# A change to a kernel

A Trainium2 kernel in raw Bass. Each change is traced through the code before it is run; then its result is given, and at the end why.

## The inputs

From the reference program:

~~~python
D_MODEL = 2048
BATCH = 1
SEQ = 128
DEPTH = 1
DEC_BATCH = 1
DEC_SEQ = 512
PAST_LEN = 128
GRID_W = 64
NA_HEADS = 8
NA_HEAD_DIM = 128
NA_WIN_ROWS = 8
NA_WIN_COLS = 16
MLA_HEADS = 8
MLA_NOPE_DIM = 128
MLA_ROPE_DIM = 64
MLA_V_DIM = 128
Q_LORA = 512
KV_LORA = 512
NA_WIDTH = NA_HEADS * NA_HEAD_DIM
MLA_WIDTH = MLA_HEADS * MLA_V_DIM
MIX_WIDTH = NA_WIDTH + MLA_WIDTH
IN_COLS = 3 * NA_WIDTH + Q_LORA + KV_LORA + MLA_ROPE_DIM
D_FF = -(-8 * D_MODEL // (3 * 256)) * 256
ROPE_THETA = 10000.0
LN_EPS = 1e-5
RMS_EPS = 1e-6
ALPHA = (2.0 * DEPTH) ** 0.25
BETA = (8.0 * DEPTH) ** -0.25
Q_BLOCK = 128
NA_SCALE = NA_HEAD_DIM ** -0.5
MLA_SCALE = (MLA_NOPE_DIM + MLA_ROPE_DIM) ** -0.5
kernel_name = "hybrid_natten_mla_dit_step"
_drawn_inputs = setup_inputs
def setup_inputs(seed: int = 0) -> dict:
    key = jax.random.key(seed)
    ks = jax.random.split(key, 32)
    nrm = lambda k, shape, s: jax.random.normal(k, shape, jnp.float32) * s
    return {
        "x_prompt": nrm(ks[0], (BATCH, SEQ, D_MODEL), 1.0),
        "x_sample": nrm(ks[1], (DEC_BATCH, DEC_SEQ, D_MODEL), 1.0),
        "cache_na_k": nrm(ks[2], (DEC_BATCH, DEPTH, PAST_LEN, NA_HEADS, NA_HEAD_DIM), 1.0),
        "cache_na_v": nrm(ks[3], (DEC_BATCH, DEPTH, PAST_LEN, NA_HEADS, NA_HEAD_DIM), 1.0),
        "cache_mla_ckv": nrm(ks[4], (DEC_BATCH, DEPTH, PAST_LEN, KV_LORA), 1.0),
        "cache_mla_krope": nrm(ks[5], (DEC_BATCH, DEPTH, PAST_LEN, MLA_ROPE_DIM), 1.0),
        "c": nrm(ks[6], (DEC_BATCH, D_MODEL), 1.0),
        "c_ctx": nrm(ks[7], (D_MODEL,), 1.0),
        "w_mod": nrm(ks[8], (DEPTH, D_MODEL, 6 * D_MODEL), 0.5 * D_MODEL ** -0.5),
        "b_mod": nrm(ks[9], (DEPTH, 6 * D_MODEL), 0.02),
        "w_in": nrm(ks[10], (DEPTH, D_MODEL, IN_COLS), D_MODEL ** -0.5),
        "q_a_norm": 1.0 + nrm(ks[11], (DEPTH, Q_LORA), 0.02),
        "kv_a_norm": 1.0 + nrm(ks[12], (DEPTH, KV_LORA), 0.02),
        "w_q_b": nrm(ks[13], (DEPTH, Q_LORA, MLA_HEADS * (MLA_NOPE_DIM + MLA_ROPE_DIM)), Q_LORA ** -0.5),
        "w_kv_b": nrm(ks[14], (DEPTH, KV_LORA, MLA_HEADS * (MLA_NOPE_DIM + MLA_V_DIM)), KV_LORA ** -0.5),
        "na_rpb": nrm(ks[15], (DEPTH, NA_HEADS, 2 * NA_WIN_ROWS - 1, 2 * NA_WIN_COLS - 1), 0.1),
        "w_o": nrm(ks[16], (DEPTH, MIX_WIDTH, D_MODEL), BETA * MIX_WIDTH ** -0.5),
        "ln1_g": 1.0 + nrm(ks[17], (DEPTH, D_MODEL), 0.02),
        "ln1_b": nrm(ks[18], (DEPTH, D_MODEL), 0.02),
        "w_gu": nrm(ks[19], (DEPTH, D_MODEL, 2 * D_FF), D_MODEL ** -0.5),
        "w_down": nrm(ks[20], (DEPTH, D_FF, D_MODEL), BETA * D_FF ** -0.5),
        "ln2_g": 1.0 + nrm(ks[21], (DEPTH, D_MODEL), 0.02),
        "ln2_b": nrm(ks[22], (DEPTH, D_MODEL), 0.02),
    }
def setup_inputs(seed=0):
    import zlib
    import numpy as np
    out = dict(_drawn_inputs(seed))
    spreads = {}
    factors = {'cache_na_k': 8.0,
     'cache_na_v': 7.28,
     'cache_mla_ckv': 8.0,
     'cache_mla_krope': 8.0,
     'q_a_norm': 8.0,
     'kv_a_norm': 2.909,
     'w_q_b': 4.693,
     'na_rpb': 64.0,
     'ln1_g': 7.555,
     'ln1_b': 7.64,
     'ln2_g': 7.684,
     'ln2_b': 7.808}
    for name, (base, spread) in spreads.items():
        noise = np.random.default_rng([zlib.crc32(name.encode()), seed]).standard_normal(out[name].shape)
        drawn = base * np.exp(spread * noise) if base else spread * noise
        out[name] = __import__('jax').numpy.asarray(drawn.astype(out[name].dtype))
    for name, factor in factors.items():
        out[name] = (out[name] * factor).astype(out[name].dtype)
    return out
~~~

## The kernel

This version passes the check below. Parts that the changes do not touch are left out, as marked.

~~~python
import concourse.bass as bass
from concourse import mybir
from contextlib import ExitStack
P = 128
D = 2048
KD = D // P
LAT = 512
CTX = 128
T = LAT + CTX
TT = T // P
LT = LAT // P
HT = T // 2
NH = 8
GRID = 64
WR, WC = 8, 16
RPB = (2 * WR - 1) * (2 * WC - 1)
LORA = 512
KL = LORA // P
ROPE = 64
# ... lines 20 to 34 left out
B_QL = B_KVL + 8
B_KR = B_QL + 8
B_QR = B_KR + 1
B_VM = B_QR + 2
B_HEAD = B_VM + 4
B_WO = B_HEAD + NH
B_END = B_WO + 4 * 8
# ... lines 42 to 48 stand in the diff
    if b < 8:
        return [16 + b]
    return [24 + 2 * (b - 8) + x for x in range(2)] if b < 12 else [64 + 2 * (b - 12) + x for x in range(2)]
def stream_order():
    order = [("w", n) for n in range(B_V + 2)]
    m = 0
    for b in range(16):
# ... lines 56 to 61 left out
    for b in range(16):
        if B_KVL + b + 2 < B_QR:
            order.append(("w", B_KVL + b + 2))
        order += [("m", m) for m in lat_mods(b)]
    order += [("w", n) for n in range(B_QR, B_HEAD + 1)] + [("m", 72), ("m", 73), ("w", B_HEAD + 1)]
# ... lines 67 to 81 left out
    earlier = [folds(v) for v in FOLDED[:FOLDED.index(u)] if u < 9 and MOD_BUF[v] == MOD_BUF[u]]
    return max(earlier, default=0)
# ... lines 84 to 108 left out
COLS = GRID // LT
class Chain:
    def __init__(self, engine, sem):
        self.engine, self.sem, self.n, self.i, self.per = engine, sem, 0, None, 0
    def link(self, ins):
        ins.then_inc(self.sem, 1)
        self.n += 1
        self.engine.wait_ge(self.sem, self.n if self.i is None else self.i * self.per + self.n)
# ... lines 117 to 130 left out
def build(nc, wstream, xT, xtok, cond, bmod, rpb, kcT, vc, ckvcT, krcT, lncol, lnrow, latg, bcol, rope, cap, ident, sel,
# ... lines 132 to 135 left out
    PAD = GRID - WC
    rpbpad = nc.dram_tensor("rpbpad", (PAD + NH * RPB + PAD,), f32, kind="Internal").ap()
    tbl = nc.dram_tensor("tbl", (NH, COLS, 2 * WR - 1, 3 * COLS), f32, kind="Internal").ap()
# ... lines 139 to 143 left out
    with ctx:
# ... lines 145 to 153 left out
        idt = sb("idt", [P, P])
# ... lines 155 to 157 left out
        stat = sb("stat", [P, TT, 4, 6])
# ... lines 159 to 200 left out
        hh = sb("hh", [P, KD, T], f32r, s1)
        hl = sb("hl", [P, KD, T], f32r, s1)
# ... lines 203 to 281 left out
        kvl = acc[:, 0:TT * LORA].rearrange("p (t c) -> p t c", t=TT)
        ql = acc[:, TT * LORA:2 * TT * LORA].rearrange("p (t c) -> p t c", t=TT)
# ... lines 284 to 295 left out
        krf = pb[:, 0, :]
# ... lines 297 to 299 left out
        xs = acc[:, :].rearrange("p (t c) -> p t c", t=TT)
# ... lines 301 to 309 left out
        banks = ctx.enter_context(nc.psum_tensor("banks", [P, 8, 512], f32))
        ps = [banks[:, i, :] for i in range(8)]
# ... lines 312 to 368 left out
        lat_evac = sem("lat_evac")
        lat_rt = sem("lat_rt")
        kvl_ready = sem("kvl_ready")
        ql_ready = sem("ql_ready")
# ... lines 373 to 378 left out
        tr_done = sem("tr_done")
        tr_hi = sem("tr_hi")
        tr_lo = sem("tr_lo")
# ... lines 382 to 542 left out
        def _(sp):
# ... lines 544 to 616 left out
            for t in range(LT - 1):
                sp.wait_ge(yp_ready, 2 * t + 2)
                sp.dma_start(y[t], xs[:, t, :]).then_inc(y_out, 16)
            for c in range(4):
                if c == 1:
                    sp.wait_ge(yp_ready, 2 * LT)
                    sp.dma_start(y[LT - 1], xs[:, LT - 1, :]).then_inc(y_out, 16)
                sp.wait_ge(y_ready, c + 1)
                sp.dma_start(y[LT][:, c * 512:(c + 1) * 512], xs[:, LT, c * 512:(c + 1) * 512]).then_inc(y4_out, 16)
# ... lines 626 to 628 left out
        def _(pool):
# ... lines 630 to 641 left out
            for lo, n, src in ((0, PAD, 0), (PAD, NH * RPB, 0), (PAD + NH * RPB, PAD, 0)):
                pool.dma_start(rpbpad[lo:lo + n], rpb[src:src + n]).then_inc(tbl_in, 16)
            pool.wait_ge(tbl_in, 16 * 3)
            pool.wait_ge(mod1_psum, 8)
            for a in range(NH):
                src = bass.AP(tensor=rpbpad.tensor, offset=PAD + a * RPB - 1,
                              ap=[[2 * WC - 1, 2 * WR - 1], [-1, COLS], [1, 3 * COLS]])
                pool.dma_start(tbl[a].rearrange("c m x -> m c x"), src).then_inc(tbl_in, 16)
            pool.wait_ge(tbl_in, 16 * (3 + NH))
            for a in range(NH):
                src = bass.AP(tensor=tbl.tensor, offset=(a * COLS * (2 * WR - 1) + WR - 1) * 3 * COLS,
                              ap=[[(2 * WR - 1) * 3 * COLS, COLS], [-3 * COLS, WR], [1, 3 * P]])
                pool.dma_start(near[a].rearrange("(r c) x -> c r x", r=WR), src).then_inc(tbl_in, 16)
# ... lines 655 to 664 left out
            pool.dma_start(idt[:, :], ident).then_inc(na_consts_in, 16)
# ... lines 666 to 684 left out
            def v_of_head(a, src):
                nc.gpsimd.tensor_copy(vh[:, :, :], src[:, :, bass.ds(a * P, P)]).then_inc(vh_ready, 1)
# ... lines 687 to 710 left out
            pool.wait_ge(kvl_ready, TT)
            pool.dma_start(s_ckv, kvl[:, LT, :]).then_inc(skv_out, 16)
            pool.wait_ge(used, B_QR)
# ... lines 714 to 729 left out
            def residual_in(c):
                cols = slice(c * 512, (c + 1) * 512)
                if c:
                    pool.wait_ge(xs_in, 16 * c)
                pool.dma_start(xs[:, :, cols], xtok[:, :, cols]).then_inc(xs_in, 16)
# ... lines 735 to 752 left out
            for t in range(TT):
# ... lines 754 to 757 left out
                pool.dma_start(x1scr[:, t * D:(t + 1) * D], xs[:, t, :]).then_inc(x1_out, 16)
# ... lines 759 to 773 left out
            for c in range(4):
# ... lines 775 to 778 left out
                cols = slice(c * 512, (c + 1) * 512)
                pool.dma_start(gb[:, :, :], lnrow[0:1, 0:2, cols].to_broadcast([P, 2, 512])).then_inc(ln_in, 16)
                pool.dma_start(xs[:, :, cols], x1v[:, :, cols]).then_inc(x1_in, 16)
# ... lines 782 to 790 left out
            for t in range(LT):
                pool.wait_ge(xn_ready, 5 + t + 1)
                nc.gpsimd.tensor_tensor(xs[:, t, :], xs[:, t, :], lng, ALU.mult).then_inc(yp_ready, 1)
                pool.wait_ge(yp_ready, 2 * t + 1)
                nc.gpsimd.tensor_tensor(xs[:, t, :], xs[:, t, :], lnb[:, :], ALU.add).then_inc(yp_ready, 1)
# ... lines 796 to 799 left out
        def _(act):
            own = Chain(act, act_own)
            act.dma_start(condf[:, :, :], cond).then_inc(cond_in, 16)
            act.dma_start(selt[:, :], sel).then_inc(consts_in, 16)
            def split(i, n):
                act.wait_ge(loaded[slot_of("w", n)], at(i, 32, in_count("w", n)))
                if i is not None or n >= B_V + 2:
                    act.wait_ge(used, at(i, 4, n - 1))
                if n == B_KR:
                    for half in range(2):
                        ins = nc.scalar.activation(kr_part(n, half)[:, :, 0, :], kr_raw(n, half), ACT.Copy)
                    ins.then_inc(hi_ready, 1)
                else:
                    nc.scalar.activation(hi_of(n), raw[:, slot_of("w", n), :], ACT.Copy).then_inc(hi_ready, 1)
            act.wait_ge(cond_in, 16)
            nc.scalar.activation(conds[:, 0], condf[:, :, :], ACT.Exp, scale=-1.0).then_inc(cond_exp, 1)
            def mod_split(n):
# ... lines 817 to 819 left out
                nc.scalar.activation(mhi[:, n % 3, :], mraw(n), ACT.Copy).then_inc(mod_hi, 1)
            def mod_row(c):
# ... lines 822 to 824 left out
                nc.scalar.activation(modrow[:, c % 2, :], ps[MOD_BANKS[c % 2]][0:4, :], ACT.Copy).then_inc(modrow_ready, 1)
# ... lines 826 to 835 left out
            def h_high(k):
                if k % 2 == 0:
                    act.wait_ge(h_scaled, k // 2 + 1)
                nc.scalar.activation(hh[:, k, :], pb[:, k % 3, :], ACT.Copy).then_inc(h_hi, 1)
# ... lines 840 to 856 left out
            for b in range(6, 16):
                if b % 8 == 7:
                    c = b // 8
                    for t, bank in enumerate(TOK_BANKS):
# ... lines 861 to 864 left out
                        nc.scalar.activation(vall[:, dst, c * 512:(c + 1) * 512], ps[bank][:, :],
                                             ACT.Copy).then_inc(v_evac, 1)
                split(None, B_V + b + 2)
            def stage(i, a, s, na, parts=(0, 1)):
# ... lines 869 to 874 left out
                if 2 <= s < 7 and 0 in parts:
# ... lines 876 to 879 left out
                    if t < LT:
# ... lines 881 to 883 left out
                        if na and t == 3:
                            nc.scalar.activation(kst[:, :], ps[5][:, 2 * P:3 * P], ACT.Copy).then_inc(kst_ready, 1)
                        last = ps[5][:, P:2 * P] if na else ps[7][:, 0:P]
                        nc.scalar.activation(PT[:, 4, t * P:(t + 1) * P], last, ACT.Copy).then_inc(pt_free, 1)
                    else:
                        nc.scalar.activation(PTc[:, :], ps[6][:, 0:P], ACT.Copy).then_inc(pt_free, 1)
# ... lines 890 to 904 left out
                if s == 7 and 1 in parts:
# ... lines 906 to 909 left out
                    nc.scalar.activation(by_column(ost[:, 0:LAT], False), by_column(ps[bk][:, :], True), ACT.Copy)
                    nc.scalar.activation(ost[:, LAT:T], ps[bc][:, 0:CTX], ACT.Copy).then_inc(o_evac, 1)
            def q_copy(blocks):
                act.wait_ge(used, blocks)
                nc.scalar.activation(qT[:, 0:HT], ps[0][:, 0:HT], ACT.Copy)
                nc.scalar.activation(qT[:, HT:T], ps[1][:, 0:HT], ACT.Copy).then_inc(q_evac, 1)
            def na_iter(i, stages):
                for g in range(4):
# ... lines 918 to 924 left out
                    split(i, B_NA + g + 2)
# ... lines 926 to 930 left out
            def copy_chunk(dst, c):
                for t, bank in enumerate(TOK_BANKS):
# ... lines 933 to 936 left out
                    nc.scalar.activation(dst[:, t, :], ps[bank][:, :], ACT.Copy).then_inc(lat_evac, 1)
            def norm_chunk(dst, c):
                for t in range(TT):
                    if t == 0:
                        act.wait_ge(lat_evac, c * TT + TT)
                    own.link(nc.scalar.activation(sq, dst[:, t, :], ACT.Square, accum_out=small[:, t:t + 1]))
                if c:
                    act.wait_ge(kvl_ready, 1)
                nc.scalar.activation(small[:, 8:8 + TT], small[:, 0:TT], ACT.Sqrt, scale=1.0 / LORA,
                                     bias=RMS_EPS).then_inc(lat_rt, 1)
            for b in range(17):
                if b == 7:
                    copy_chunk(kvl, 0)
                if b == 15:
                    copy_chunk(ql, 1)
                if b == 16:
                    norm_chunk(ql, 1)
                    act.wait_ge(used, B_KR + 1)
                    for half in range(2):
                        ins = nc.scalar.activation(krf[:, half * HT:(half + 1) * HT], ps[half][:, 0:HT], ACT.Copy)
                    ins.then_inc(krf_evac, 1)
                if B_KVL + b + 2 < B_QR:
                    split(None, B_KVL + b + 2)
                if b < 8:
                    stage(None, NH - 1, b, True)
# ... lines 962 to 975 stand in the diff
                else:
                    dst = qlh[:, :, t * P:(t + 1) * P]
                nc.scalar.activation(dst, src, ACT.Copy).then_inc(tr_hi, 1)
            act.wait_ge(mla_in, 48)
            nc.scalar.activation(krS[:, LAT:LAT + CTX], krs[:, :], ACT.Copy)
            nc.scalar.activation(ckvh[:, :, LAT:LAT + CTX], ckvs[:, :, :], ACT.Copy).then_inc(tr_hi, 1)
            split(None, B_QR + 2)
            for t, bank in enumerate(QR_BANKS):
                tile_done(act, qr_done, 0, t, LT, B_QR + 2)
                if t == 0:
                    act.wait_ge(tr_lo, 2 * TT)
                nc.scalar.activation(ql[:, t, :], ps[bank][:, :], ACT.Copy).then_inc(qr_evac, 1)
            split(None, B_QR + 3)
            act.wait_ge(tr_done, 2 * TT + 1)
            nc.scalar.activation(krS[:, 0:LAT], ps[4][:, :], ACT.Copy)
            nc.scalar.activation(krS[:, LAT + CTX:KEYS], ps[5][:, 0:CTX], ACT.Copy).then_inc(krt_evac, 1)
            for c in range(2):
                split(None, B_VM + 2 * c + 2)
                for t, bank in enumerate(QR_BANKS + [4]):
# ... lines 995 to 997 left out
                    nc.scalar.activation(vm[:, t, c * 512:(c + 1) * 512], ps[bank][:, :], ACT.Copy).then_inc(vm_evac, 1)
                    if c and t == 0:
                        act.wait_ge(na_consts_in, 16 * NA_CONSTS)
                        nc.scalar.activation(small[:, 24:25], idt[:, 0:1], ACT.Exp)
                split(None, B_VM + 2 * c + 3)
                if c == 0:
                    for t in range(TT):
                        for half in range(2):
                            act.wait_ge(qrt_done, 2 * t + half + 1)
                            nc.scalar.activation(qrS[:, 4 * half:4 * half + 4, t * P:(t + 1) * P],
                                                 ps[5 + half][:, :].rearrange("p (h q) -> p h q", h=4),
                                                 ACT.Copy).then_inc(qrt_evac, 1)
            def o_part(k):
                act.wait_ge(o_in[k % 3], 16 * (k // 3 + 1))
                nc.scalar.activation(oh[:, k, :], o_stage(k), ACT.Copy).then_inc(o_hi, 1)
            for h in range(NH + 1):
                last, cur, more = NH + h - 1, NH + h, h < NH
                if more:
                    act.wait_ge(q_done, 3 * h + 1)
                    nc.scalar.activation(qh[:, 0:HT], ps[2][:, 0:HT], ACT.Copy).then_inc(kq_hi, 1)
                    for r in range(2):
                        act.wait_ge(q_done, 3 * h + 2 + r)
                        nc.scalar.activation(kh[:, r * KEYS // 2:(r + 1) * KEYS // 2], ps[r][:, 0:KEYS // 2],
                                             ACT.Copy).then_inc(kq_hi, 1)
# ... lines 1022 to 1026 left out
                if more:
                    act.wait_ge(used, B_HEAD + h + 1)
                    nc.scalar.activation(qh[:, HT:T], ps[3][:, 0:HT], ACT.Copy).then_inc(kq_hi, 1)
# ... lines 1030 to 1054 left out
            def plain_high(x):
                act.wait_ge(gu_in[x], 16)
                nc.scalar.activation(pwh[x], raw[:, x, :], ACT.Copy).then_inc(pw_hi, 1)
# ... lines 1058 to 1081 left out
            def a_high(n):
                act.wait_ge(a_staged2 if on_dve(n) else a_staged, evacs(n))
                h = n // KD
                nc.scalar.activation(plain_act(n)[0], staged(n)[:, h * HT:(h + 1) * HT], ACT.Copy).then_inc(a_hi, 1)
# ... lines 1086 to 1092 left out
            def piece_high(q):
# ... lines 1094 to 1100 left out
                nc.scalar.activation(ring(ringh, q % 4), gu[:, 4 * x:4 * x + 4, u, :], ACT.Copy).then_inc(ghi, 1)
            def s_high(u):
# ... lines 1103 to 1105 left out
                nc.scalar.activation(actl[:, u, :], sumf[:, u, :], ACT.Copy).then_inc(sy_hi, 1)
            def gu_hi(i, j, h):
                u, half = divmod(h, 2)
                if u in (1, 2, 3, 6):
                    act.wait_ge(t_ready, at(i, 8, 4 * (j - PLAIN) + {1: 1, 2: 2, 3: 3, 6: 4}[u]))
                else:
                    act.wait_ge(gu_in[half if u == 0 else 2 + half], at(i, 32, 16 * (j + 1)))
                act.wait_ge(gused, gu_at(i, j, h - 3))
                nc.scalar.activation(ring(ringh, (HALF * j + h) % 4), gu_source(u, half), ACT.Copy).then_inc(ghi, 1)
            def gate0(i, j):
                act.wait_ge(gused, gu_at(i, j, 12))
                nc.scalar.activation(ev[:, 4, :], ps[0][:, 0:HT], ACT.Silu).then_inc(gate0_read, 1)
# ... lines 1118 to 1167 left out
            def fk_split(p):
# ... lines 1169 to 1180 left out
                nc.scalar.activation(fslot(p)[:, 0], fk_stage[b], ACT.Copy).then_inc(fk_hi, 1)
            def d_split(d):
# ... lines 1183 to 1187 left out
                nc.scalar.activation(dw(d)[0], raw[:, d % 4, :], ACT.Copy).then_inc(dhi, 1)
# ... lines 1189 to 1211 left out
        def _(dve):
            V = nc.vector
            own = Chain(dve, dve_own)
            def split(i, n):
                dve.wait_ge(hi_ready, at(i, 4, n + 1))
                if n == B_KR:
                    dve.wait_ge(na_consts_in, 16 * NA_CONSTS)
                    V.tensor_tensor(id2, idt[:, 0:ROPE], idt[:, ROPE:P], ALU.add)
                    for half in range(2):
                        v = kr_part(n, half)
                        ins = V.tensor_tensor(v[:, :, 1, :], kr_raw(n, half), v[:, :, 0, :].bitcast(f32), ALU.subtract)
                    ins.then_inc(lo_ready, 1)
                else:
                    V.tensor_tensor(lo_of(n), raw[:, slot_of("w", n), :], hi_of(n).bitcast(f32),
                                    ALU.subtract).then_inc(lo_ready, 1)
# ... lines 1227 to 1253 left out
            def fold(u):
                dve.wait_ge(lo_ready, POS[("m", 8 * u + 7)] + 1)
                if 4 <= u < 12:
                    out = part[:, u // 4, :].rearrange("p (q u c j) -> p u c j q", q=4, u=4, c=2)[:, u % 4]
                    src = macc_of(u).rearrange("p c (j q i) -> p c j q i", j=4, i=32)
                    out, src = out.rearrange("p c j q -> p (c j) q"), src.rearrange("p c j q i -> p (c j) q i")
                else:
                    out = part[:, 0, :].rearrange("p (c u b) -> p u c b", c=2, u=4)[:, u % 4]
                    src = macc_of(u).rearrange("p c (b i) -> p c b i", i=32)
                V.tensor_reduce(out, src, AX.X, ALU.add, apply_transpose=True).then_inc(folded, 1)
            def gate_band(g):
                dve.wait_ge(msum, (1, 4)[g])
                dve.wait_ge(brow_in, 32 * (g + 1))
                V.tensor_tensor(gband[:, :], ps[4][:, 0:32], gband[:, :], ALU.add).then_inc(grow_ready, 1)
# ... lines 1268 to 1297 left out
            def h_low(k):
                dve.wait_ge(h_hi, k + 1)
                V.tensor_tensor(hl[:, k, :], pb[:, k % 3, :], hh[:, k, :].bitcast(f32), ALU.subtract).then_inc(h_ready, 1)
# ... lines 1301 to 1355 left out
            def na_iter(i, stages):
                for g in range(4):
# ... lines 1358 to 1363 left out
                    split(i, B_NA + g + 2)
# ... lines 1365 to 1369 left out
            with dve.Fori(1, NH) as i:
                own.enter(i, 1, 14)
                na_iter(i, True)
                own.leave(NH - 1)
            def norm_chunk(dst, c, done):
                dve.wait_ge(lat_rt, c + 1)
                own.link(V.reciprocal(small[:, 16:16 + TT], small[:, 8:8 + TT]))
# ... lines 1377 to 1381 left out
            def both(x, nh):
                return x.rearrange("p (h c) -> p h c", h=nh).unsqueeze(2).to_broadcast([P, nh, 2, ROPE])
            def rotate(dst, src, tmp_, t, nh):
# ... lines 1385 to 1388 left out
                for q in range(2):
                    for u in range(2):
                        ins = V.tensor_tensor(v(tmp_)[:, :, q, u, :], v(src)[:, :, q, 1 - u, :],
                                              sn[:, q, u, :].unsqueeze(1).to_broadcast([P, nh, 16]), ALU.mult)
                own.link(ins)
                own.link(V.tensor_tensor(src.rearrange("p (h c) -> p h c", h=nh), src.rearrange("p (h c) -> p h c", h=nh),
                                         cos.unsqueeze(1).to_broadcast([P, nh, ROPE]), ALU.mult))
                return V.tensor_tensor(twice(dst, nh), both(src, nh), both(tmp_, nh), ALU.add)
            for u in range(4, 8):
                fold(u)
            for b in range(17):
                if B_KVL + b + 2 < B_QR:
                    split(None, B_KVL + b + 2)
                if b < 8:
                    stage(None, NH - 1, b, True)
                if b < 16:
                    for m in lat_mods(b):
                        gemv(None, m)
                if b == 9:
                    norm_chunk(kvl, 0, kvl_ready)
# ... lines 1409 to 1426 stand in the diff
                own.link(rotate(krr[:, t, :], kr[:, t, :], krr[:, LT, 0:ROPE], t, 1))
            V.tensor_copy(twice(krr[:, LT, :], 1), both(kr[:, LT, :], 1)).then_inc(kr_ready, 1)
            dve.wait_ge(tr_hi, 2 * TT + 1)
            V.tensor_tensor(ckvl[:, :, LAT:LAT + CTX], ckvs[:, :, :], ckvh[:, :, LAT:LAT + CTX].bitcast(f32),
                            ALU.subtract).then_inc(tr_lo, 1)
            split(None, B_QR + 2)
            def rotary_low(t):
                for half in range(2):
                    dve.wait_ge(qrt_evac, 2 * t + half + 1)
                    q = qrS[ROPE:P, 4 * half:4 * half + 4, t * P:(t + 1) * P]
                    V.tensor_tensor(q, ps[5 + half][ROPE:P, :].rearrange("p (h q) -> p h q", h=4), q.bitcast(f32),
                                    ALU.subtract).then_inc(qrt_lo, 1)
            for t in range(TT):
                dve.wait_ge(qr_evac, t + 1)
                if t < LT:
                    if t:
                        dve.wait_ge(qr_roped, t)
                    rotate(qrd(t), ql[:, t, :], sq, t, NH).then_inc(qr_roped, 1)
                else:
                    rotary_low(0)
                    V.tensor_copy(twice(qrd(t), NH), both(ql[:, t, :], NH)).then_inc(qr_roped, 1)
                if t == 1:
                    dve.wait_ge(krt_evac, 1)
                    for cols, src in ((slice(0, LAT), ps[4][:, :]), (slice(LAT + CTX, KEYS), ps[5][:, 0:CTX]),
                                      (slice(LAT, LAT + CTX), krs)):
                        ins = V.tensor_tensor(krl[:, cols], src, krS[:, cols].bitcast(f32), ALU.subtract)
                    ins.then_inc(krt_lo, 1)
                if t < 2:
                    fold((3, 8)[t])
                if t in (0, 1, 3):
                    split(None, B_VM + 1 + (t + 1) // 2)
            for t in range(1, TT):
                rotary_low(t)
            split(None, B_HEAD)
# ... lines 1461 to 1463 left out
            split(None, B_HEAD + 1)
            for h in range(NH + 1):
                if h:
                    stage(None, NH + h - 1, 5, False)
                if h < NH:
                    if h:
                        gemv(None, 72 + 3 * h)
                    def low(j, dst, src, hi):
                        dve.wait_ge(kq_hi, 4 * h + j)
                        V.tensor_tensor(dst, src, hi.bitcast(f32), ALU.subtract).then_inc(kq_lo, 1)
# ... lines 1474 to 1489 left out
            def stats(t):
                V.bn_aggr(mv[:, t, :], stat[:, t, :, :].rearrange("p c s -> p (c s)")).then_inc(var_ready, 1)
            def scales(n):
                t = n % TT
                dve.wait_ge(sd_ready, n + 1)
                own.link(V.reciprocal(norm[:, t, 0:1], rstd[:, t:t + 1]))
                V.tensor_scalar(norm[:, t, 1:2], mv[:, t, 0:1], norm[:, t, 0:1], -1.0, ALU.mult,
                                ALU.mult).then_inc(norm_ready, 1)
            def centre(t, n):
                dve.wait_ge(norm_ready, t + 1)
                v = pair_half(xs[:, t, :], n)
                V.tensor_scalar(v, v, norm[:, t, 0:1], norm[:, t, 1:2], ALU.mult, ALU.add).then_inc(xc_ready, 1)
            def wo_sum(c, t):
                v = xs[:, t, c * 512:(c + 1) * 512]
                dve.wait_ge(wo_evac, c * TT + t + 1)
                own.link(V.scalar_tensor_tensor(out=v, in0=v, scalar=ALPHA, in1=tmp[:, t % 2, 0:512], op0=ALU.mult,
# ... lines 1506 to 1509 left out
            def mod2_parts():
# ... lines 1511 to 1514 left out
                own.link(V.transpose(mcol[:, 1, :], ps[6][:, 0:32]))
                chunks = lambda x: x.rearrange("p (u j) c -> p u c j", u=4)
                cols = lambda x: mcol[:, x, :].rearrange("p (u c j) -> p u c j", u=4, c=2)
                V.tensor_tensor(chunks(mod2[:, 0:KD, :]), cols(0), chunks(bc2[:, 0:KD, :]), ALU.add)
                for c in range(2):
                    ins = V.scalar_tensor_tensor(out=chunks(mod2[:, KD:2 * KD, :])[:, :, c], in0=cols(1)[:, :, c],
                                                 scalar=1.0, in1=chunks(bc2[:, KD:2 * KD, :])[:, :, c], op0=ALU.add,
                                                 op1=ALU.add)
                own.link(ins)
# ... lines 1524 to 1526 left out
                own.link(V.tensor_tensor(bsc, mod2[:, KD:2 * KD, :], lb, ALU.mult))
                own.link(V.tensor_tensor(mod2[:, 0:KD, :], mod2[:, 0:KD, :], bsc, ALU.add))
                V.tensor_tensor(mod2[:, KD:2 * KD, :], mod2[:, KD:2 * KD, :], lg, ALU.mult).then_inc(mod2_ready, 1)
            for b in range(32):
                if b < 7:
                    for k in (range(4) if b == 0 else range(2 * b + 2, 2 * b + 4)):
# ... lines 1533 to 1538 stand in the diff
                    dve.wait_ge(xs_in, 16 * (c + 1))
                    if c == 0:
                        dve.wait_ge(gate_in, 48)
                    for t, bank in enumerate(TOK_BANKS):
                        tile_done(dve, wo_done, c * LT, t, LT, B_WO + 8 * c + 8)
                        V.tensor_tensor(tmp[:, t % 2, 0:512], ps[bank][:, :], gate[:, t // LT, cols],
                                        ALU.mult).then_inc(wo_evac, 1)
                        if c == 3 and t:
                            scales(t - 1)
                        if c < 3 or t < LT:
                            wo_sum(c, t)
# ... lines 1550 to 1561 stand in the diff
                if b < 3:
                    fold(9 + b)
                if b == 2:
# ... lines 1565 to 1573 stand in the diff
                if n < KD:
                    ins = V.tensor_scalar(a[:, 0:3 * P], o[:, 0:3 * P], mod2[:, KD + k, 0:1], mod2[:, k, 0:1],
                                          ALU.mult, ALU.add)
                else:
                    for c in range(2):
                        ins = V.tensor_scalar(a[:, (3 + c) * P:(4 + c) * P], o[:, c * P:(c + 1) * P],
                                              mod2[:, KD + k, c:c + 1], mod2[:, k, c:c + 1], ALU.mult, ALU.add)
                ins.then_inc(a_staged2, 1)
            def a_low(n):
# ... lines 1583 to 1585 left out
                V.tensor_tensor(lo, staged(n)[:, h * HT:(h + 1) * HT], hi.bitcast(f32), ALU.subtract).then_inc(a_ready, 1)
            def plain_f(j):
                dve.wait_ge(silu_done, j + 1)
                for h in range(2):
                    v, bank = fst[:, j, h * HT:(h + 1) * HT], ps[6 + h] if j else ps[2 * h + 1]
                    ins = V.tensor_tensor(v, v, bank[:, 0:HT], ALU.mult)
# ... lines 1592 to 1597 left out
            def s_sum(u):
# ... lines 1599 to 1608 left out
                else:
                    own.link(ins)
# ... lines 1611 to 1613 left out
            def gu_lo(i, j, h):
                u, half = divmod(h, 2)
                s = (HALF * j + h) % 4
                dve.wait_ge(ghi, gu_at(i, j, h + 1))
                V.tensor_tensor(ring(ringl, s), gu_source(u, half), ring(ringh, s).bitcast(f32),
# ... lines 1619 to 1647 left out
            def gate_right(i, j):
                dve.wait_ge(gused, gu_at(i, j, HALF))
                V.tensor_tensor(ev[:, 6, :], ev[:, j % 2, :], ps[3][:, 0:HT], ALU.add).then_inc(gate1_ready, 1)
            def f_right(i, j):
                dve.wait_ge(act1_ready, at(i, 2, j + 1 - PLAIN))
                V.tensor_tensor(fst[:, j % 2, HT:T], ev[:, 7, :], ev[:, 8, :], ALU.mult).then_inc(f_ready, 1)
            def gu_body(i, j):
# ... lines 1655 to 1657 left out
                for h in range(HALF):
# ... lines 1659 to 1673 left out
                    if h == 11:
                        dve.wait_ge(gused, gu_at(i, j, 8))
                        v = ev[:, j % 2, :]
                        V.tensor_tensor(v, v, ps[1][:, 0:HT], ALU.add).then_inc(evd, 1)
# ... lines 1678 to 1680 left out
                    if h == 13:
                        dve.wait_ge(gused, gu_at(i, j, 10))
                        V.tensor_tensor(ev[:, 5, :], ev[:, j % 2, :], ps[2][:, 0:HT], ALU.add).then_inc(evd, 1)
# ... lines 1684 to 1737 left out
            def evac(m, t, c):
                cols = slice(c * 512, (c + 1) * 512)
# ... lines 1740 to 1748 left out
                V.tensor_tensor(dst, xs[:, t, cols], o, ALU.add).then_inc(down_evac, 1)
# ... lines 1750 to 1801 left out
            for c in range(4):
                cols = slice(c * 512, (c + 1) * 512)
# ... lines 1804 to 1809 left out
        def _(pe):
            mm = nc.tensor.matmul
# ... lines 1812 to 1817 left out
            def quarter_sums(group, bank, last):
                pe.wait_ge(folded, folds(last))
                mm(ps[bank][:, 0:32], part[:, group, :], fold4[:, :], start=True, stop=True).then_inc(msum, 1)
# ... lines 1821 to 1832 left out
            def feat_block(n, bh, bl, k0, first, last, before=None, after=None, widths=(HT, HT), banks=(0, 1, 2, 3), b2=None,
                           outs=range(4)):
                for o in outs:
                    if before:
                        before(o)
                    half, w = o % 2, widths[o // 2]
# ... lines 1839 to 1904 left out
            def stage(i, a, s, na, kcached=None, h=None, only=None):
                A = lambda c: at(i, 5, 5 * a + c)
                one = (lambda c: a + c if i is None else i + a + c)
                def scores():
                    if s < 5:
# ... lines 1910 to 1929 left out
                        if not na:
                            if s < LT:
                                mla_scores(ps[bk][:, 0:HT], slice(0, HT))
                                mla_scores(ps[bk + 1][:, 0:HT], slice(HT, T)).then_inc(scores_ready, 1)
                            else:
                                mla_scores(ps[4][:, 0:CTX], slice(T, KEYS)).then_inc(scores_ready, 1)
                        elif s < LT:
                            mm(ps[bk][:, 0:NEAR[s]], qT[:, o], kT[:, KEY0[s] * P:KEY1[s] * P], start=True, stop=True)
                            mm(ps[bk + 1][:, 0:CTX], qT[:, o], kcached, start=True, stop=True).then_inc(scores_ready, 1)
                        else:
                            mm(ps[4][:, 0:CTX], qT[:, o], kT[:, LAT:T], start=True, stop=True).then_inc(scores_ready, 1)
                def transposes():
                    if 2 <= s < 7:
# ... lines 1943 to 1948 left out
                        if t < LT:
# ... lines 1950 to 1955 left out
                            nc.tensor.transpose(last, pb[:, t % 3, n:n + CTX], idt[:, :]).then_inc(pt_ready, 1)
                        else:
                            nc.tensor.transpose(ps[6][:, 0:P], pb[:, t % 3, 0:P], idt[:, :]).then_inc(pt_ready, 1)
# ... lines 1959 to 1967 left out
                if s == 7:
# ... lines 1969 to 1971 left out
                    if na:
                        mm(ps[bk][:, :], vh[:, LT, :], PT[:, LT, :], start=True, stop=False)
                        for k in (0, 2, 3):
                            mine = [t for t in range(LT) if KEY0[t] <= k < KEY1[t]]
                            q = slice(mine[0] * P, (mine[-1] + 1) * P)
                            mm(ps[bk][:, q], vh[:, k, :], PT[:, k, q], start=False, stop=False)
                        mm(ps[bk][:, :], vh[:, 1, :], PT[:, 1, :], start=False, stop=True)
                    else:
                        for k in range(5):
                            mm(ps[bk][:, :], vh[:, k, :], PT[:, k, :], start=(k == 0), stop=(k == 4))
                    mm(ps[bk + 1][:, 0:CTX], vh[:, 5, :], PTc[:, :], start=True, stop=True).then_inc(pv_ready, 1)
            def na_iter(i, stages):
                for g in range(4):
# ... lines 1985 to 1992 left out
                    feat_block(n, hh, hl, 4 * g, g == 0, g == 3, before=before, outs=(0, 1))
# ... lines 1994 to 1998 left out
                    feat_block(n, hh, hl, 4 * g, g == 0, g == 3, before=before, outs=(2, 3)).then_inc(used, 1)
                    if stages:
                        stage(i, -1, 2 * g + 1, True, kct[:, i - 1, :])
                    elif g == 1:
                        pe.wait_ge(v_evac, 2 * TT)
            pe.wait_ge(na_consts_in, 16 * NA_CONSTS)
# ... lines 2005 to 2010 stand in the diff
                if b < 16:
                    c, q = divmod(b, 8)
                    before = None
                    if c == 0 and q == 0:
                        def before(t):
                            if t < 4:
                                pe.wait_ge(q_evac if t < 2 else k_evac, NH)
                    elif q == 0:
                        before = lambda t: pe.wait_ge(lat_evac, t + 1)
                    ins = tok_block(n, hh, hl, 2 * q, q == 0, q == 7, TOK_BANKS, before=before,
                                    after=(lambda t, ins: ins.then_inc(lat_done, 1)) if q == 7 else None)
                    ins.then_inc(used, 1)
                else:
                    for half in range(2):
                        pe.wait_ge(lat_evac, TT + half + 1)
                        m = slice(half * HT, (half + 1) * HT)
                        for k in range(KD):
                            both = (lo_of(n) if k >= KD // 2 else hi_of(n))[:, k % (KD // 2) * P:(k % (KD // 2) + 1) * P]
# ... lines 2029 to 2034 stand in the diff
                        ins = mm(ps[4][:, t * ROPE:(t + 1) * ROPE], krf[:, t * P:(t + 1) * P], id2, start=True, stop=True)
# ... lines 2036 to 2051 stand in the diff
                tok_block(n, qlh, qll, 2 * q, q == 0, q == 1, QR_BANKS,
                          before=(lambda t: pe.wait_ge(tr_lo, TT + t + 1)) if q == 0 else None,
                          after=(lambda t, ins: ins.then_inc(qr_done, 1)) if q else None
                          ).then_inc(used, 1)
            pe.wait_ge(kr_ready, 1)
            for t in range(TT):
                out = ps[4][:, t * P:(t + 1) * P] if t < LT else ps[5][:, 0:P]
                ins = nc.tensor.transpose(out, krr[:, t, :], idt[:, :])
            ins.then_inc(tr_done, 1)
            def turn_q(t):
                pe.wait_ge(qr_roped, t + 1)
                for h in range(NH):
                    if t and h % 4 == 0:
                        pe.wait_ge(qrt_lo, 2 * t - 1 + h // 4)
                    ins = nc.tensor.transpose(ps[5 + h // 4][:, h % 4 * P:(h % 4 + 1) * P],
                                              qrd(t)[:, h * 2 * ROPE:(h + 1) * 2 * ROPE], idt[:, :])
                    if h % 4 == 3:
                        ins.then_inc(qrt_done, 1)
            for c in range(2):
                for q in range(2):
# ... lines 2072 to 2074 left out
                    if not c and not q:
                        pe.wait_ge(mla_in, 48)
                        pe.wait_ge(tr_lo, 2 * TT + 1)
# ... lines 2078 to 2087 left out
            def last_values(t):
# ... lines 2089 to 2092 left out
                if t < LT:
                    o = slice(t * P, (t + 1) * P)
                    for k in range(5):
                        mm(ps[5][:, o], vh[:, k, :], PT[:, k, o], start=(k == 0), stop=(k == 4))
                else:
                    mm(ps[4][:, 0:CTX], vh[:, 5, :], PTc[:, :], start=True, stop=True).then_inc(pv_ready, 1)
# ... lines 2099 to 2245 left out
            def gu_body(i, j):
                for h in range(HALF):
                    u, half = divmod(h, 2)
# ... lines 2249 to 2373 left out
def _constants(np):
    f32 = np.float32
    half = ROPE // 2
# ... lines 2377 to 2401 left out
    ins = [nc.dram_tensor("in_" + n, arrays[n].shape, mybir.dt.float32, kind="ExternalInput").ap() for n in _NAMES]
# ... lines 2403 to 2409 left out
~~~

## The check

Each version is built for the chip and then run in the instruction-level simulator with its race detector on. The run must end, and the outputs must be finite and agree with the reference within bounds. A version can fail by a data race, a semaphore race, a deadlock, NaN or inf, wrong values, a read of memory that it has not written, or a refusal by the build. The simulator fills memory that was never written with NaN and refuses most reads of bytes that still belong to an earlier tile.

## Change 1, to the kernel above

~~~diff
--- before.py
+++ after.py
@@ -42,7 +42,6 @@
 B_FF = W_ROW + B_END + 128
 V_MODS = [0] * 6 + [1] * 2 + [2] * 6 + [1] * 2
 WO_MODS = [0 if b < 4 or b > 27 or b in (6, 7, 14, 15, 22, 23) else 1 if b in (4, 5, 8, 16) else 2 for b in range(32)]
-WO_FOLDS = {14: [12], 22: [13], 28: [14, 15]}
 MOD_BUF = [0, 1, 2, 3, 2, 3, 0, 1, 0, 2, 3, 1, 0, 1, 2, 3]
 FOLDED = [0, 1, 4, 5, 6, 7, 2, 3, 8, 9, 10, 11, 12, 13, 14, 15]
 def lat_mods(b):
@@ -962,14 +961,15 @@
                 if b == 8:
                     norm_chunk(kvl, 0)
             split(None, B_QR)
-            split(None, B_QR + 1)
             act.wait_ge(krf_turned, 1)
             nc.scalar.activation(kr, ps[4][:, 0:TT * ROPE].rearrange("p (t c) -> p t c", t=TT),
                                  ACT.Copy).then_inc(kr_evac, 1)
             for j in range(2 * TT):
                 t = j % TT
+                if j == TT:
+                    split(None, B_QR + 1)
                 act.wait_ge(tr_done, j + 1)
-                src = ps[j % 4][:, :].rearrange("p (k q) -> p k q", k=KL)
+                src = ps[(j + 2) % 4][:, :].rearrange("p (k q) -> p k q", k=KL)
                 if j < TT:
                     o = t if t < LT else LT + 1
                     dst = ckvh[:, :, o * P:(o + 1) * P]
@@ -1409,18 +1409,19 @@
                 if b == 7:
                     fold(2)
             norm_chunk(ql, 1, ql_ready)
-            split(None, B_QR)
-            split(None, B_QR + 1)
             for j in range(2 * TT):
                 t = j % TT
+                if j == TT:
+                    split(None, B_QR)
                 dve.wait_ge(tr_hi, j + 1)
-                src = ps[j % 4][:, :].rearrange("p (k q) -> p k q", k=KL)
+                src = ps[(j + 2) % 4][:, :].rearrange("p (k q) -> p k q", k=KL)
                 if j < TT:
                     o = t if t < LT else LT + 1
                     h_, l_ = ckvh[:, :, o * P:(o + 1) * P], ckvl[:, :, o * P:(o + 1) * P]
                 else:
                     h_, l_ = qlh[:, :, t * P:(t + 1) * P], qll[:, :, t * P:(t + 1) * P]
                 V.tensor_tensor(l_, src, h_.bitcast(f32), ALU.subtract).then_inc(tr_lo, 1)
+            split(None, B_QR + 1)
             dve.wait_ge(kr_evac, 1)
             dve.wait_ge(na_consts_in, 16 * NA_CONSTS)
             for t in range(LT):
@@ -1533,6 +1534,7 @@
                         o_part(k)
                 if b == 31:
                     plain_low(0)
+                    gate_band(1)
                 if b % 8 == 7:
                     c = b // 8
                     cols = slice(c * 512, (c + 1) * 512)
@@ -1550,12 +1552,12 @@
                         if c == 3 and t < LT:
                             own.link(V.bn_stats(stat[:, t, c, :], xs[:, t, cols]))
                             stats(t)
-                    if c < 3:
-                        for t in range(TT):
-                            ins = V.bn_stats(stat[:, t, c, :], xs[:, t, cols])
-                        own.link(ins)
                 if b < 30:
                     split(None, B_WO + b + 2)
+                if b in (7, 15, 23):
+                    for t in range(TT):
+                        ins = V.bn_stats(stat[:, t, c, :], xs[:, t, cols])
+                    own.link(ins)
                 m = 96 + sum(WO_MODS[:b])
                 for x in range(WO_MODS[b]):
                     gemv(None, m + x)
@@ -1565,9 +1567,9 @@
                     gate_band(0)
                 if b == 5:
                     mod2_parts()
-                for u in WO_FOLDS.get(b, ()):
-                    fold(u)
-            gate_band(1)
+                if b == 28:
+                    for u in range(12, 16):
+                        fold(u)
             def a_part(n):
                 dve.wait_ge(xt_ready, n + 1)
                 k, a, o = n % KD, staged(n), turned(n)
@@ -2005,6 +2007,15 @@
             na_iter(None, False)
             with pe.Fori(1, NH) as i:
                 na_iter(i, True)
+            def turn_latent(j):
+                t = j % TT
+                src = kvl if j < TT else ql
+                pe.wait_ge(kvl_ready if j < TT else ql_ready, t + 1)
+                if j >= 4:
+                    pe.wait_ge(tr_lo, j - 3)
+                for k in range(KL):
+                    ins = nc.tensor.transpose(ps[(j + 2) % 4][:, k * P:(k + 1) * P], src[:, t, k * P:(k + 1) * P], idt[:, :])
+                ins.then_inc(tr_done, 1)
             for b in range(17):
                 n = B_KVL + b
                 arrived(None, n)
@@ -2029,6 +2040,9 @@
                             mm(ps[half][:, 0:HT], both, hh[:, k, m], start=(k == 0), stop=False)
                             ins = mm(ps[half][:, 0:HT], both, hl[:, k, m], start=False, stop=(k == KD - 1))
                     ins.then_inc(used, 1)
+                    pe.wait_ge(lat_evac, 2 * TT)
+                    turn_latent(0)
+                    turn_latent(1)
                     pe.wait_ge(krf_evac, 1)
                     pe.wait_ge(o_evac, NH)
                     for t in range(TT):
@@ -2036,16 +2050,8 @@
                     ins.then_inc(krf_turned, 1)
                 if b < 8:
                     stage(None, NH - 1, b, True, kct[:, NH - 1, :])
-            pe.wait_ge(lat_evac, 2 * TT)
-            for j in range(2 * TT):
-                t = j % TT
-                src = kvl if j < TT else ql
-                pe.wait_ge(kvl_ready if j < TT else ql_ready, t + 1)
-                if j >= 4:
-                    pe.wait_ge(tr_lo, j - 3)
-                for k in range(KL):
-                    ins = nc.tensor.transpose(ps[j % 4][:, k * P:(k + 1) * P], src[:, t, k * P:(k + 1) * P], idt[:, :])
-                ins.then_inc(tr_done, 1)
+            for j in range(2, 2 * TT):
+                turn_latent(j)
             for q in range(2):
                 n = B_QR + q
                 arrived(None, n)
~~~

### Trace

1. Diff, in order.
- `WO_FOLDS` is deleted.
- ACT: `split(None, B_QR + 1)` moves to `j == TT`. The source bank becomes `ps[(j + 2) % 4]`.
- DVE: `split(None, B_QR)` moves to `j == TT` and `split(None, B_QR + 1)` moves after the loop. Same new bank index.
- DVE, wo loop: `gate_band(1)` moves to b == 31 (bank 4, `msum`, `grow_ready`). `bn_stats` for c < 3 moves after `split`. Folds 12 to 15 all run at b == 28.
- PE: `turn_latent(j)` replaces the inline loop. Tiles 0 and 1 run before the `krf` transposes, tiles 2 to 9 after the b loop, in banks `(j + 2) % 4`.

2. ACT and DVE splits: can they deadlock? ACT runs `split(None, B_QR)` before its loop. Its split of B_QR+1 waits `used` >= B_QR, which PE reaches at the end of the B_KR block, before `turn_latent(0)`. DVE's `split(None, B_QR)` at j = 5 needs only the hi written before ACT's loop, and it comes after `tr_lo` = 5. PE at j = 8 waits `tr_lo` >= 5, already reached by then. PE at j = 9 waits 6, which needs ACT j = 5 (after its split) and DVE j = 5 (after its split); neither split needs a later transpose. The load of B_QR+1 could at most need lo of B_QR or earlier, and DVE reaches that without ACT's second half. The SP loader lines are left out. No cycle shows.

3. Early turns on PE. Before `turn_latent(0)` stands `pe.wait_ge(lat_evac, 2 * TT)`, so ACT has emptied every `TOK_BANKS` bank of the ql chunk. ACT does that at b == 15, without needing anything later from PE. Tile 0 goes to bank 2 and tile 1 to bank 3, while the B_KR products occupy banks 0 and 1, which ACT copies to `krf`. These banks differ. `kvl_ready` >= 1 and >= 2 come from DVE at b == 9. The `krf` work still waits `krf_evac`, and tile 2 (bank 0) and tile 3 (bank 1) are issued after that wait, so the `krf` reads are over.

4. Ring reuse for the turns. Tile 4 goes to bank 2 and waits `tr_lo` >= 1, tile 0 subtracted. Tile 7 goes to bank 1, waiting `tr_lo` >= 4, tile 3 done. Tile 9 goes to bank 3, waiting `tr_lo` >= 6, tile 5 done ((5+2)%4 = 3). ACT's read precedes DVE's through `tr_hi`. Readers use the same index as the writer. The ring itself is consistent.

5. Who takes the banks next? The QR block: `tok_block(n, qlh, qll, 2 * q, q == 0, q == 1, QR_BANKS, before=(lambda t: pe.wait_ge(tr_lo, TT + t + 1)) if q == 0 else None`. Tile t overwrites `QR_BANKS[t]` with DVE known to have finished only turns up to j = 5 + t. The last turn in each bank was, before: bank 2 j=6, bank 3 j=7, bank 0 j=8, bank 1 j=9. Now: bank 0 j=6, bank 1 j=7, bank 2 j=8, bank 3 j=9. So the earliest safe t was 1, 2, 3, 4 for banks 2, 3, 0, 1, and is now 1, 2, 3, 4 for banks 0, 1, 2, 3.

6. Which order can `QR_BANKS` have? Its definition is left out, but the printed lines narrow it. Right after the QR blocks PE waits only `kr_ready` and transposes `krr` into banks 4 and 5, with no wait on `qr_evac`, so neither bank can hold a QR result. DVE waits `qr_evac` up to 5, so five distinct banks come from {0,1,2,3,6,7}, and at least three of banks 0 to 3 are among them. The passing version needs bank 2 at t>=1, bank 3 at t>=2, bank 0 at t>=3 and bank 1 at t>=4. With both demands together, banks 0 and 2 need t>=3 and banks 1 and 3 need t>=4. That leaves only positions 3 and 4 for three or more banks. No order satisfies both. With four of them present, the passing order is some spare bank, then 2, 3, 0, 1.

7. Does another wait cover it? Take that order at t = 1: PE writes bank 2 after `tr_lo` >= 7, so turns 0 to 6 are finished. Bank 2 holds turn 8, which ACT reads for `tr_hi` 9 and DVE for `tr_lo` 9. `arrived` for B_QR leans on DVE's split at j == 5, so it gives about `tr_lo` >= 5 at most; B_QR+1 is split after the loop, but that gates only q = 1. PE has already issued turns 8 and 9, and its last wait there was `tr_lo` >= 6. Nothing orders the QR matmul into bank 2 behind the reads of turn 8. The Trainium skill's PSUM page says TensorE writing a bank and quadrant that ScalarE or VectorE reads is a collision which the hardware neither arbitrates nor stalls. The body of `tok_block` is left out; ascending tiles is what `lat_evac, t + 1` and the per-tile counts imply.

8. The wo loop. Folds 12 to 15 use buffers 0 to 3 of `MOD_BUF`, all distinct, and are only later than before, with 14 and 15 at the same b. `bn_stats` follows its linked `wo_sum` writes on DVE and keeps its own link, with `c` set in the same pass. `gate_band(1)` at b == 31 waits `msum` >= 4; the folds come three blocks earlier and the split of block 31 happened at b == 29, so PE is not held by DVE there. PE's placement of the quarter sums is left out. No printed line makes a fault of this.

9. Weighing: the splits, the early turns and the ring close. The QR block's per-tile waits were matched to the old rotation of banks, and rotating by two leaves at least one tile written before its bank's last turn is read. That is an unordered access on every schedule, even where timing might spare the values. The forecast is a data race in a PSUM bank between the QR matmuls and the ACT and DVE reads of late turns.

Verdict before the run: it fails with a data race (chance of passing: 7 in 100).

### Result

The version failed with a data race.

~~~text
PsumBankConflict: PSUM bank conflict (core 0): PE WRITE(banks) and the earlier Activation READ(banks) both use PSUM bank 2, partitions 0-31, and nothing orders them: the earlier instruction is Activation instruction #404 and engine PE is only synchronized with Activation instructions through #402.
Prior Instruction I-2083 : ACT Activation wait:S[tr_done]>=9 out=[dt.float32r@qlh_set+384:[[2560, 128], [640, 4], [1, 128]]] in=[dt.float32@banks_set+1024:[[4096, 128], [1, 512]], 0, 1, 0] func=ActivationFunctionType.Copy  update:S[tr_hi]++1
Current Instruction I-8996 :  PE Matmult wait:S[tr_lo]>=7 out=[dt.float32@banks_set+1024:[[4096, 128], [1, 512]]] in=[dt.float32r@whi_set+1024:[[2048, 128], [1, 512]], dt.float32r@qlh_set+128:[[2560, 128], [1, 128]]] start_tensor_calc=True stop_tensor_calc=False tile_size=(128, 128) tile_position=(0, 0) 
~~~

## Trying a fix

Steps 5 to 7 found it. PE's `tr_lo` >= 7 is the QR wait for t = 1, writing bank 2. Activation's `tr_done` >= 9 is its read of turn 8, now in that bank. PE needs a wait covering each bank's last turn.

~~~diff
--- before.py
+++ after.py
@@ -2057,5 +2057,5 @@
                 arrived(None, n)
                 tok_block(n, qlh, qll, 2 * q, q == 0, q == 1, QR_BANKS,
-                          before=(lambda t: pe.wait_ge(tr_lo, TT + t + 1)) if q == 0 else None,
+                          before=(lambda t: pe.wait_ge(tr_lo, 2 * TT if t else TT + 1)) if q == 0 else None,
                           after=(lambda t, ins: ins.then_inc(qr_done, 1)) if q else None
                           ).then_inc(used, 1)
~~~

From t = 1 on, PE waits for `tr_lo` >= 10, so DVE, and ACT before it through `tr_hi`, have left all four banks whatever the order of `QR_BANKS`. Tile 0 likely takes a spare bank and keeps its count of 6. No cycle shows: the ten turns and their splits need no QR product. The main risk is a second fault around `gate_band(1)` at b == 31, whose PE side is left out. Chance of passing: 83 in 100.

The patched version passed the check.

The run confirms that the raised count closes the race and that no cycle stands in the way; the patched version was not run on a chip. The patch cures the fault and keeps the whole change. In the order that step 6 deduces, t = 1 needs only `tr_lo` >= 9, so one turn of overlap is given up there. The spare bank of tile 0, and the claim that the splits need no QR product, rested partly on left-out lines.

## Why change 1 failed

The deciding rule is in the message and on the Trainium skill's PSUM page: accesses by two engines to one bank and quadrant must be ordered. Before the change each QR wait, `TT + t + 1`, reached the last turn of its bank under `ps[j % 4]`.

By that page the hardware does not arbitrate: an overlap raises an error and mostly gives the reader wrong data. A QR write ahead of the read would also destroy turn 8. A chip is exposed to harm; not run.

The trace in hindsight. The forecast of the failure was right, and steps 5 to 7 decided it.

`QR_BANKS` is left out; step 6 deduced its order on the premise that all four of banks 0 to 3 are in it. The message settles that bank 2 stands at t = 1; the other places stay unconfirmed. Step 7 guessed at `arrived` ("about `tr_lo` >= 5 at most") and at ascending tiles inside `tok_block`; the report that PE is synchronized only through #402 settles that no hidden wait covers this read. The loader in step 2 and the quarter sums in step 8 rested on left-out lines. The patched version keeps the moved splits, folds and `gate_band(1)`, so under the check they do no harm.

To carry over. When a ring of PSUM banks is rotated, recompute each bank's last use and compare it with the per-tile wait counts of the next block that takes those banks, besides checking reuse inside the ring.
